# A change to a kernel

A Trainium2 kernel in Tile. Each change is traced through the code before it is run; then its result is given, and at the end why.

## The inputs

From the reference program:

~~~python
D_MODEL = 1024
BATCH = 1
SEQ = 2048
DEPTH = 1
MIX_WIDTH = D_MODEL
SB_WIDTH = D_MODEL // 2
SB_HEADS = 8
SB_HEAD_DIM = SB_WIDTH // SB_HEADS
POOL_WIDTH = MIX_WIDTH - SB_WIDTH
POOL_WINDOWS = (2, 4, 8, 16)
POOL_GROUPS = len(POOL_WINDOWS)
POOL_GROUP_DIM = POOL_WIDTH // POOL_GROUPS
IN_WIDTH = 3 * SB_WIDTH + POOL_WIDTH
D_FF = -(-8 * D_MODEL // (3 * 256)) * 256
Q_BLOCK = 128
N_MOD = 6
EPS = 1e-6
kernel_name = "hybrid_stickbreak_pool_block"
_drawn_inputs = setup_inputs
def setup_inputs(seed: int = 0) -> dict:
    key = jax.random.key(seed)
    ks = jax.random.split(key, 16)
    f32 = jnp.float32
    def nrm(k, shape, fan_in):
        return jax.random.normal(k, shape, f32) * fan_in ** -0.5
    def gain(k):
        return 1.0 + 0.05 * jax.random.normal(k, (DEPTH, D_MODEL), f32)
    return {
        "x": jax.random.normal(ks[0], (BATCH, SEQ, D_MODEL), f32),
        "c": jax.random.normal(ks[1], (BATCH, D_MODEL), f32),
        "w_cond": nrm(ks[2], (DEPTH, D_MODEL, N_MOD * D_MODEL), D_MODEL),
        "b_cond": 0.01 * jax.random.normal(ks[3], (DEPTH, N_MOD * D_MODEL), f32),
        "g_mix_pre": gain(ks[4]),
        "g_mix_post": gain(ks[5]),
        "w_in": nrm(ks[6], (DEPTH, D_MODEL, IN_WIDTH), D_MODEL),
        "w_pool": nrm(ks[7], (DEPTH, POOL_GROUPS, POOL_GROUP_DIM, POOL_GROUP_DIM), POOL_GROUP_DIM),
        "pool_scale": 1.0 + 0.1 * jax.random.normal(ks[8], (DEPTH, POOL_WIDTH), f32),
        "w_out": nrm(ks[9], (DEPTH, MIX_WIDTH, D_MODEL), MIX_WIDTH),
        "g_ffn_pre": gain(ks[10]),
        "g_ffn_post": gain(ks[11]),
        "w_gate": nrm(ks[12], (DEPTH, D_MODEL, D_FF), D_MODEL),
        "w_up": nrm(ks[13], (DEPTH, D_MODEL, D_FF), D_MODEL),
        "w_down": nrm(ks[14], (DEPTH, D_FF, D_MODEL), D_FF),
    }
def setup_inputs(seed=0):
    import zlib
    import numpy as np
    out = dict(_drawn_inputs(seed))
    spreads = {}
    factors = {'b_cond': 3.724}
    for name, (base, spread) in spreads.items():
        noise = np.random.default_rng([zlib.crc32(name.encode()), seed]).standard_normal(out[name].shape)
        drawn = base * np.exp(spread * noise) if base else spread * noise
        out[name] = __import__('jax').numpy.asarray(drawn.astype(out[name].dtype))
    for name, factor in factors.items():
        out[name] = (out[name] * factor).astype(out[name].dtype)
    return out
~~~

## The kernel

This version passes the check below. Parts that the changes do not touch are left out, as marked.

~~~python
import itertools
from contextlib import ExitStack
import concourse.bass as bass
import concourse.tile as tile
from concourse import mybir
from concourse.masks import make_identity
from concourse._compat import with_exitstack
F32 = mybir.dt.float32
F32R = mybir.dt.float32r
AF = mybir.ActivationFunctionType
ALU = mybir.AluOpType
ET = mybir.EngineType
# ... lines 13 to 40 left out
def block_kernel(ctx, tc, x, c, w_cond, b_cond, g_mix_pre, g_mix_post, w_in, w_pool,
# ... lines 42 to 44 left out
    of = out[0]
# ... lines 46 to 61 left out
    def open_pool(stack, name, bufs=1, side=None):
# ... lines 63 to 92 left out
    def rstd_of(pool, ss, name):
        v = pool.tile([P, 1], F32, tag="rs_v", bufs=2, name=f"{name}_v")
        nc.vector.tensor_scalar(v, ss, 1.0 / D, EPS, ALU.mult, ALU.add)
# ... lines 96 to 98 left out
    def modulated_t(pool, new_ps, xs, a, b, name):
        for half in range(2):
# ... lines 101 to 104 left out
            h32 = ft("tr", f"{name}_h{half}", (P, 4, P)) if pool is fx else pool.tile([P, 4, P], F32, tag="h32", bufs=4, name=f"{name}_h{half}")
            for j in range(4):
# ... lines 107 to 110 left out
                else:
                    nc.vector.tensor_scalar(h32[:, j, :], pt[:, j * P:(j + 1) * P],
                                            a[:, kc:kc + 1], b[:, kc:kc + 1], ALU.mult, ALU.add)
# ... lines 114 to 117 left out
    psp = ctx.enter_context(tc.tile_pool(name="ps1", bufs=2, space=PSUM, reuse_waits="tile"))
    c1 = open_pool(ph1, "c1")
    wst = open_pool(ph1, "wst", bufs=2)
    up = open_pool(ph1, "up")
# ... lines 122 to 140 left out
    nc.gpsimd.affine_select(out=neg32, in_=neg32, compare_op=ALU.is_gt, fill=NEG, base=0,
# ... lines 142 to 151 left out
    wsp = open_pool(hts, "wsp", bufs=2, side="right")
# ... lines 153 to 177 left out
    def cond_step(acc, kc, wc):
        if kc == 0:
            nc.vector.tensor_scalar_mul(acc, wc, cs[:, 0:1])
        else:
            nc.vector.scalar_tensor_tensor(acc, wc, cs[:, kc:kc + 1], acc, ALU.mult, ALU.add)
# ... lines 183 to 186 left out
    def column_part(acc, part, dst):
# ... lines 188 to 191 left out
        nc.vector.tensor_tensor(dst, ps[:, 0:KC], colv[:, part * KC:(part + 1) * KC], ALU.add)
    def plus_one_times(dst, g0):
        nc.vector.scalar_tensor_tensor(dst, dst, 1.0, colv[:, g0:g0 + KC], ALU.add, ALU.mult)
# ... lines 195 to 210 left out
    def cond_sums(part, acc):
# ... lines 212 to 214 left out
        for kc in range(KC):
            while ahead_wc and len(coming_wc) <= 4:
                p, k = ahead_wc.pop(0)
                coming_wc.append(cond_load(p, k, new_wc(f"wc{p}_{k}") if k < 6 else spare[:, k - 6]))
            wc = coming_wc.pop(0)
            if kc < 6:
                cond_step(acc, kc, wc)
            else:
                nc.scalar.mul(wc, wc, cs[:, kc:kc + 1])
                other = wc if kc == 6 else other
                if kc == 7:
                    nc.gpsimd.tensor_tensor(wc, wc, other, ALU.add)
                    last_sum[part] = wc
            if kc == 0 and part in (2, 5):
                nc.vector.tensor_tensor(acc[0:1, :], acc[0:1, :], b, ALU.add)
            yield
    def cond_end(part, acc):
        yield
        yield
        nc.vector.tensor_tensor(acc, acc, last_sum.pop(part), ALU.add)
        for _ in range(1 if part in (2, 5) else 6):
            yield
        if part in (2, 5):
            yield from gate_part(acc, part, *((g_mix_post, gmd) if part == 2 else (g_ffn_post, gfd)))
        else:
            column_part(acc, part, mods["bf" if part == 3 else "af"])
            if part == 4:
                plus_one_times(mods["af"], 56)
    def rest_of_cond():
        end = iter(())
        for part in (2, 3, 4, 5):
            acc = new_acc(part)
            for _ in cond_sums(part, acc):
                next(end, None)
                yield
            for _ in end:
                pass
            end = cond_end(part, acc)
        for _ in end:
            yield
    def normed_rows(tb, j, xs=None):
        t0 = tb * TB + j * P
        xt = tokp.tile([P, D], F32, tag="xt", name=f"xt{tb}_{j}")
        ss = tokp.tile([P, 1], F32, tag="ss", name=f"ss{tb}_{j}")
        if xs is None:
            xs = tokp.tile([P, D], F32, tag="xs", name=f"xs{tb}_{j}")
            nc.sync.dma_start(xt, xf[t0:t0 + P, :])
            nc.scalar.activation(xs, xt, AF.Square, accum_out=ss)
        else:
            nc.scalar.activation(xt, xs, AF.Square, accum_out=ss)
            xt = xs
        r = rstd_of(tokp, ss, f"x{tb}_{j}")
        if tb == 1:
            return lambda: nc.scalar.mul(xs, xt, r) if j % 2 else nc.vector.tensor_scalar_mul(xs, xt, r)
        nc.vector.tensor_scalar_mul(xs, xt, r)
        return xs
    def tokens(tb, k, cols=slice(0, TB)):
        if tb == 1:
            both = ht[1][k // HK]
            return both[:, 0, k % HK, cols], both[:, 1, k % HK, cols]
        return ht[tb][0][:, k, cols], ht[tb][1][:, k, cols]
    def new_tokens(tb):
        pool = {0: ha, 2: hb, 3: ha}[tb]
        ht[tb] = (pool.tile([P, KC, TB], F32R, tag="hi", name=f"hth{tb}"),
                  pool.tile([P, KC, TB], F32R, tag="lo", name=f"htl{tb}"))
    def put_tokens(tb, j, xs):
        hi, lo = ht[tb]
        cols = slice(j * P, (j + 1) * P)
        for kcs, h32 in modulated_t(tokp, t_ps, xs, mods["am"], mods["bm"], f"x{tb}_{j}"):
            eng = nc.gpsimd if kcs.start == 0 else nc.vector
            def low(h=hi[:, kcs, cols], l=lo[:, kcs, cols], src=h32, eng=eng):
                nc.scalar.copy(h, src)
                eng.tensor_tensor(l, src, raw(h), ALU.subtract)
            lows.append(low)
            if len(lows) > 1:
                lows.pop(0)()
            yield
        if j == 3:
            lows.pop(0)()
    def token_ops(tb):
        new_tokens(tb)
        xs = normed_rows(tb, 0)
        yield
        for j in range(4):
            nxt = normed_rows(tb, j + 1) if j < 3 else None
            yield from put_tokens(tb, j, xs)
            xs = nxt
    def store_qk(tb, ps, dst, name):
        pool, tag, bufs = (tokp, "e", 2) if tb < 2 else (wst, "e", 1)
# ... lines 304 to 309 stand in the diff
        m = None
        if tb > 1:
            m = up.tile([P, TB], F32, tag="um", name=f"um{g}_{tb}")
        def take():
            if m is None:
                nc.scalar.copy(u[:, 16:], ps)
            else:
                nc.scalar.mul(u[:, 16:], ps, 1.0 / win)
                nc.scalar.copy(m, ps)
            if tb == 2:
                nc.scalar.mul(u[:, 0:16], halo[g], 1.0 / win)
            else:
                nc.gpsimd.tensor_copy(u[:, 0:16], halo[g])
            nc.gpsimd.tensor_copy(halo[g], u[:, TB:TB + 16])
        yield take
        prev, step, ahead, n = u, 1, 1, 0
        while step < win:
            cur = up.tile([P, 16 + TB], F32, tag=f"us{n % 2}", name=f"us{g}_{tb}_{step}")
            yield lambda: (nc.gpsimd if attending else nc.vector).tensor_tensor(cur[:, ahead:], prev[:, ahead:],
                                                  prev[:, ahead - step:16 + TB - step], ALU.add)
            prev, step, ahead, n = cur, 2 * step, ahead + 2 * step, n + 1
        if m is None:
            m = up.tile([P, TB], F32, tag="um", name=f"um{g}_{tb}")
        def mean():
            if tb > 1:
                nc.gpsimd.tensor_tensor(m, prev[:, 16:], m, ALU.subtract)
                nc.sync.dma_start(mtd[tb][4 + g], m)
                return
            nc.vector.scalar_tensor_tensor(m, prev[:, 16:], 1.0 / win, u[:, 16:], ALU.mult, ALU.subtract)
            if tb == 0:
                first = up.tile([P, 16], F32, tag="uf", name=f"uf{g}")
                nc.vector.tensor_tensor(first[:, 0:win], prev[:, 16:16 + win], rcnt[:, 0:win], ALU.mult)
                nc.vector.tensor_tensor(m[:, 0:win], first[:, 0:win], u[:, 16:16 + win], ALU.subtract)
# ... lines 343 to 348 stand in the diff
            urgent.pop(0)()
        elif small:
            op = next(small[0], None)
            if op is None:
                small.pop(0)
                run_small()
            else:
                op()
    base = {"q": 0, "k": SBW, "u": 3 * SBW}
    def chunk_load(chunk, th, pair=None):
        kind, m = chunk
        nm = f"w{kind}{m}_{th}"
        w32 = wst.tile([P, KC, P], F32, tag="w32", name=f"{nm}_32")
        n0 = base[kind] + m * P
        nc.sync.dma_start(w32, rows(w_in)[:, :, n0:n0 + P])
        return (w32, *(pair or (wsp.tile([P, KC, P], F32R, tag="wh", name=f"{nm}_h"),
                                wsp.tile([P, KC, P], F32R, tag="wl", name=f"{nm}_l"))))
    def chunk_split(c, part):
        ks = slice(2 * part, 2 * part + 2)
        split(c[1][:, ks, :], c[2][:, ks, :], c[0][:, ks, :], nc.gpsimd)
    def pieces(th, chunks, tasks, loaded):
        loaded = dict(enumerate(loaded))
        todo = {}
        for n in {n: 0 for n, _ in tasks if n not in loaded}:
            at = KC * [n for n, _ in tasks].index(n)
            todo.setdefault(at + LOAD_AT[th], []).append((n, None))
            for part in range(4):
                todo.setdefault(at + SPLIT_AT[th][part], []).append((n, part))
        for at in sorted(at for at in todo if at < 0):
            for n, part in todo[at]:
                loaded[n] = chunk_load(chunks[n], th)
        for i, (n, tb) in enumerate(tasks):
            kind, m = chunks[n]
            ps = mm_ps(f"{kind}{m}_{tb}", attending)
            for k in range(KC):
                if k == 0 and th and todo.get(KC * i, [(0, 0)])[0][1] is None:
                    loaded[todo[KC * i][0][0]] = chunk_load(chunks[todo[KC * i][0][0]], th)
                    todo[KC * i].pop(0)
                w = loaded[n]
                mm3(ps, [((w[1][:, k, :], w[2][:, k, :]), tokens(tb, k))],
                    first=k == 0, last=k == KC - 1)
                for c, part in todo.get(KC * i + k, ()):
                    if part is None:
                        loaded[c] = chunk_load(chunks[c], th)
                    else:
# ... lines 394 to 400 stand in the diff
    def take_chunk(chunk, tb, ps):
        kind, m = chunk
        if kind == "u":
            ops = pool_ops(tb, ps, m)
            urgent.append(next(ops))
            small.append(ops)
        else:
            urgent.append(lambda: store_qk(tb, ps, (qd if kind == "q" else kd)[m], f"{kind}{m}"))
    def v_pieces(wvs, pool):
        for tb in (1, 0, 2, 3):
            for j in range(4):
                ps = mm_ps(f"v{tb}_{j}")
                cols = slice(j * P, (j + 1) * P)
                for k in range(KC):
                    mm3(ps, [(tokens(tb, k, cols), (wvs[0][:, k, :], wvs[1][:, k, :]))],
                        first=k == 0, last=k == KC - 1)
                    if k == KC - 1:
                        urgent.append(lambda a=(tb, j, ps, pool): store_v(*a))
                    run_small()
                    yield
    def store_v(tb, j, ps, pool):
        ve = tokp.tile([P, HEADS, 2, DH], F32R, tag="e", bufs=2, name=f"ve{tb}_{j}")
        split(ve[:, :, 0, :], ve[:, :, 1, :], ps.rearrange("p (h d) -> p h d", d=DH))
        nc.sync.dma_start(vd[tb][j * P:(j + 1) * P], raw(ve.rearrange("p h l d -> p h (l d)")))
    def drain_small():
        while small or urgent:
            run_small()
    def weave(main, sides):
        done = [0] * len(sides)
        for n, _ in enumerate(main):
            for i, (ops, first, every) in enumerate(sides):
                if n >= first + done[i] * every:
                    done[i] += 1
                    next(ops, None)
        for ops, _, _ in sides:
            for _ in ops:
                pass
    chunks = [("q", 0), ("k", 0), ("q", 1), ("u", 0), ("k", 1), ("u", 1), ("q", 2), ("u", 2), ("k", 2),
              ("u", 3), ("q", 3), ("k", 3)]
    early = [hb.tile([P, 4, D], F32, tag=tag, name=f"early_{tag}") for tag in ("hi", "lo")]
    for g in range(NG):
        nc.gpsimd.memset(halo[g], 0.0)
    new_tokens(0)
    turned = hc.tile([P, KC, TB], F32, tag="hi", name="turned")
    wcs = hc.tile([P, 4, 2, TB], F32, tag="lo", name="wcs")
    loaded = []
    def row_load(tb, j):
        t0 = tb * TB + j * P
        nc.sync.dma_start(early[tb][:, j, :], xf[t0:t0 + P, :])
        return early[tb][:, j, :]
    ready = [row_load(0, j) for j in range(4)]
    for j in range(4):
        normed_rows(0, j, ready[j])
    acc0 = new_acc(0)
    sums = [z_ps("am")]
    row = cond.tile([1, TB], F32, tag="brow", bufs=1, name="am_row")
    acc1 = cond.tile([P, D], F32, tag="acc", bufs=2, name="acc1")[:, 0:TB]
    halves = [slice(half * TB, (half + 1) * TB) for half in range(2)]
    def turn_rows(j):
        for half in range(2):
            pt = t_ps(f"x0_{j}_pt{half}")
            for k in range(4):
                nc.tensor.transpose(pt[:, k * P:(k + 1) * P], ready[j][:, (4 * half + k) * P:(4 * half + k + 1) * P], ident)
            dst = turned[:, 4 * half:4 * half + 4, j * P:(j + 1) * P]
            src = pt.rearrange("p (k t) -> p k t", t=P)
            if half:
                nc.scalar.copy(dst, src)
            else:
                nc.vector.tensor_copy(dst, src)
    def sums_load(half, pair):
        two = wcs[:, pair]
        nc.sync.dma_start(two, wc_rows[:, 2 * pair:2 * pair + 2, halves[half]])
        wc = cond.tile([P, 2, TB], F32, tag="wc", bufs=4, name=f"wc1_{half}_{pair}")
        nc.sync.dma_start(wc, wc_rows[:, 2 * pair:2 * pair + 2, D + half * TB:D + (half + 1) * TB])
        return two, wc
    def sums_step(half, pair, two, wc):
        for kk in range(2):
            kc = 2 * pair + kk
            cond_step(acc0[:, halves[half]], kc, two[:, kk])
            if not half or kk:
# ... lines 481 to 483 left out
    def sums_end(half):
# ... lines 485 to 495 left out
        nc.vector.tensor_tensor(bm, ps[:, KC + 4 * half:KC + 4 * half + 4], colv[:, ks], ALU.add)
        nc.vector.tensor_tensor(am, ps[:, ks], colv[:, KC + 4 * half:KC + 4 * half + 4], ALU.add)
        nc.vector.scalar_tensor_tensor(am, am, 1.0, colv[:, 48 + 4 * half:52 + 4 * half], ALU.add, ALU.mult)
    def modulate(tb, kc, src):
# ... lines 500 to 503 left out
        nc.vector.tensor_scalar(h32, src, a, b, ALU.mult, ALU.add)
# ... lines 505 to 515 left out
    def first_products(n, tb, *ks):
        if (n, tb) not in first_ps:
            first_ps[n, tb] = first_banks.get((n, tb), z_ps)(f"first{n}_{tb}")
# ... lines 519 to 526 left out
        if ks[-1] == KC - 1:
            take_chunk(chunks[n], tb, ps)
# ... lines 529 to 532 left out
    loaded += [chunk_load(chunks[n], 0) for n in range(2)]
    early1 = [row_load(1, j) for j in range(4)]
    coming = [sums_load(1, pair) for pair in range(2)]
    loaded.append(chunk_load(chunks[2], 0, [tokp.tile([P, KC, P], F32R, tag="xs", name=f"third{n}") for n in "hl"]))
# ... lines 537 to 581 left out
    loaded.append(chunk_load(chunks[3], 0, [tokp.tile([P, KC, P], F32R, tag="xt", name=f"fourth{n}") for n in "hl"]))
    for ks in ((4, 5), (6, 7)):
        for n in range(3):
# ... lines 585 to 587 left out
            run_small()
    spare = hc.tile([P, 4, D], F32, tag="hi", name="spare")
    rest = rest_of_cond()
    for n in range(3):
        for ks in ((4, 5), (6, 7)):
            first_products(n, 1, *ks)
            run_small()
# ... lines 595 to 597 left out
    tasks = [(n, tb) for n in range(3, len(chunks)) for tb in range(2)]
# ... lines 599 to 615 left out
    weave(pieces(0, chunks, tasks, loaded),
          [(rest, 0, 3.2), (v_weight_ops(), 112, 1.6)])
    drain_small()
# ... lines 619 to 632 left out
        w32 = hc.tile([P, KC, TB], F32, tag="hi", name="wo32")
# ... lines 634 to 670 left out
    drain_small()
    pro.close()
    att = open_pool(ph1, "att", bufs=2)
    qkp = open_pool(ph1, "qk", bufs=2)
    kv = {}
    def block_loads(h, tb):
        hp, j = h // 2, h % 2
        r = slice(j * DH, (j + 1) * DH)
        kt = qkp.tile([P, TB], F32R, tag="kt", bufs=6, name=f"kt{h}_{tb}")
        vt = att.tile([P, 4, P], F32R, tag="vt", bufs=6, name=f"vt{h}_{tb}")
        kv[h, tb] = kt, vt
        qt = qkp.tile([P, 2, TB], F32R, tag="qt", name=f"qt{h}_{tb}")
        for l in range(2):
            half = slice(l * DH, (l + 1) * DH)
            nc.sync.dma_start(raw(qt[half]), qd[hp][tb][:, r, :].rearrange("l d t -> d l t"))
            nc.sync.dma_start(raw(kt[half]), kd[hp][tb][l, r, :])
        nc.sync.dma_start(raw(vt), vd[tb][:, h, :].rearrange("(b p) e -> p b e", p=P))
        return qt
    qts, carries, avs, wss = {}, {}, {}, {}
    scans = []
    def weights_step(u, i):
        h, tb, sc = u
        diag = sc == tb
        kt, qt = kv[h, sc][0], qts[h, tb]
        L = (i + 1) * P if diag else TB
        nm = f"{h}_{tb}_{sc}_{i}"
        z = z_ps(f"z{nm}")
        keys = kt[:, 0:L]
        nc.tensor.matmul(z[:, 0:L], qt[:, 0, i * P:(i + 1) * P], keys, start=True, stop=False)
        nc.tensor.matmul(z[:, 0:L], qt[:, 1, i * P:(i + 1) * P], keys, start=False, stop=not diag)
        if diag:
            nc.tensor.matmul(z[:, i * P:L], ident_r, neg_r, start=False, stop=True)
        sg = att.tile([P, TB], F32, tag="sg", bufs=5, name=f"sg{nm}")
        nc.scalar.activation(sg[:, 0:L], z[:, 0:L], AF.Sigmoid, scale=0.125)
        pr = att.tile([P, TB + 1], F32, tag="pr", bufs=PRB, name=f"pr{nm}")
        nc.scalar.activation(pr[:, 0:L], z[:, 0:L], AF.Sigmoid, scale=-0.125)
        scans.append((u, i, pr, sg, L, nm))
    def scan_step(u, i, pr, sg, L, nm):
        diag = u[1] == u[2]
        carry = carries.pop(i, None)
        if carry is None:
            nc.gpsimd.memset(pr[:, L:L + 1], 1.0)
        else:
            nc.gpsimd.tensor_copy(pr[:, L:L + 1], carry)
        nc.vector.tensor_tensor_scan(pr[:, 0:L][:, ::-1], pr[:, 0:L][:, ::-1], idle[:, 0:L],
                                     one if carry is None else carry, ALU.mult, ALU.bypass)
        if u[2]:
            carries[i] = att.tile([P, 1], F32, tag=f"carry{i}", bufs=2, name=f"carry{nm}")
            nc.gpsimd.tensor_copy(carries[i], pr[:, 0:1])
        w = att.tile([P, TB], F32, tag="w", bufs=OFF + 4, name=f"w{nm}")
        nc.gpsimd.tensor_tensor(w[:, 0:L], sg[:, 0:L], pr[:, 1:L + 1], ALU.mult)
        wss.setdefault(u, []).append(w)
    def turn_step(u, b):
        h, tb, sc = u
        i0 = b if sc == tb else 0
        lo0 = i0 * P
        nm = f"{h}_{tb}_{sc}_{b}"
        wt = t_ps(f"wt{nm}")
        for i in range(i0, 4):
            nc.tensor.transpose(wt[:, i * P:(i + 1) * P], wss[u][i][:, b * P:(b + 1) * P], ident)
        wh = att.tile([P, TB], F32R, tag="wth", bufs=4, name=f"wth{nm}")
        wl = att.tile([P, TB], F32R, tag="wtl", bufs=4, name=f"wtl{nm}")
        split(wh[:, lo0:], wl[:, lo0:], wt[:, lo0:])
        return wh, wl, lo0
    def values_step(u, b, wh, wl, lo0):
        h, tb, sc = u
        hp, j = h // 2, h % 2
        first = sc == tb and b == 0
        last = sc == 0 and b == 3
        if first:
            avs[h, tb] = av_ps(f"av{h}_{tb}")
        av = avs[h, tb]
        vb = kv[h, sc][1][:, b, :]
        nc.tensor.matmul(av[:, lo0:], vb, wh[:, lo0:], start=first, stop=False)
        nc.tensor.matmul(av[:, lo0:], vb, wl[:, lo0:], start=False, stop=last)
        if last:
            end = (h, tb) == (HEADS - 1, NTB - 1)
            o1 = (up if end else wsp).tile([P, TB], F32, tag="um" if end else "o1", bufs=1, name=f"o1_{h}_{tb}")
            nc.scalar.copy(o1, av)
            for part, dst in enumerate((mtd, mld)):
                (nc.scalar if end else nc.sync).dma_start(dst[tb][hp, j * DH:(j + 1) * DH, :], o1[part * DH:(part + 1) * DH])
# ... lines 752 to 777 stand in the diff
    attending = True
    idle = psum("z2", 1, "idle")
    nc.vector.memset(idle, 0.0)
    z_ps, t_ps, av_ps, mm_only = bank_cycle(*('z0', 'z1')), bank_cycle(*('w0', 'w1', 'a1')), bank_cycle(*('a0',)), bank_cycle(*('mm',))
    steps = [(u, i) for u in units for i in range(4)]
    def wo_load():
        nonlocal wo_next
        for l in range(2):
            nc.sync.dma_start(raw(wo[wo_next][l]), wod[wo_next][l])
        wo_next += 1
    SEQUENCE = [sb * NT // 2 + half * 4 + i for sb in range(2) for i in range(4) for half in range(2)]
    mixed = {}
    f_ps = bank_cycle("z0", "z1", "z2", "mm", "w0", "w1", "a0", "a1")
    def mix_load(T):
        tb, cols = T // 4, slice((T % 4) * P, (T % 4 + 1) * P)
        m32 = (wst if T in SEQUENCE[:2] else op0).tile([P, KC, P], F32, tag="w32", name=f"m32_{T}")
        nc.sync.dma_start(m32, mtd[tb][:, :, cols].rearrange("k p t -> p k t"))
        if T in SEQUENCE[:2]:
            if not l32s:
                both = wst.tile([P, 2, TB], F32R, tag="e", bufs=1, name="l32s")
                l32s.extend(raw(both[:, n]).rearrange("p (k t) -> p k t", k=HK) for n in range(2))
            l32 = l32s.pop(0)
        else:
            l32 = wsp.tile([P, HK, P], F32, tag="o1", bufs=1, name=f"l32_{T}")
        nc.sync.dma_start(l32, mld[tb][:, :, cols].rearrange("k p t -> p k t"))
        return T, m32, l32
    def mix_add(T, m32, l32):
        nc.gpsimd.tensor_tensor(m32[:, 0:HK], m32[:, 0:HK], l32, ALU.add)
        return T, m32
    def mix_split(T, m32):
        mh = wsp.tile([P, KC, P], F32R, tag="wh", name=f"mh_{T}")
        ml = wsp.tile([P, KC, P], F32R, tag="wl", name=f"ml_{T}")
        for half in range(2):
            ks = slice(4 * half, 4 * half + 4)
            split(mh[:, ks], ml[:, ks], m32[:, ks])
        return T, mh, ml
    def mix_products(T, mh, ml):
        pss = []
        for nh in range(2):
            cs2 = slice(nh * TB, (nh + 1) * TB)
            pss.append(f_ps(f"mix{T}_{nh}"))
            for k in range(KC):
                mm3(pss[nh], [((mh[:, k, :], ml[:, k, :]), (wo[k][0][:, cs2], wo[k][1][:, cs2]))],
                    first=k == 0, last=k == KC - 1)
                yield
        mixed[T] = pss
    FIRST_LOADS = (len(steps) - 14, len(steps) - 10)
    FIRST_SPLITS = (len(steps) - 3, len(steps) + 2)
    FIRST_ADDS = (len(steps) - 6, len(steps) - 1)
    PER_STEP = 3
    firsts, products, l32s = [], [], []
    def mix_pieces(count):
        while products and count:
            if next(products[0], 0) == 0:
                products.pop(0)
            else:
                count -= 1
    waiting = []
    spent = 0.0
    for n in range(len(steps) + OFF):
        late_values = len(waiting) > LAG and waiting[0][0][1] == waiting[0][0][2] and waiting[0][1] == 0
        if len(waiting) > LAG and not late_values:
            values_step(*waiting.pop(0))
        if n < len(steps):
            u, i = steps[n]
            if i == 0:
                unit_loads(u)
            weights_step(u, i)
            spent += 2.5 if u[1] == u[2] else 4.0
        if len(scans) > 1 or n >= len(steps) and scans:
            scan_step(*scans.pop(0))
        if n >= OFF:
            u, b = steps[n - OFF]
            waiting.append((u, b, *turn_step(u, b)))
        if late_values:
            values_step(*waiting.pop(0))
        goal = START + (N_PIECES - START) * spent / (4 * sum(area[:END]))
        while fill is not None and taken < goal:
# ... lines 856 to 861 stand in the diff
                          for tag in ("hi", "lo"))
                wo.extend((hi[:, k, :], lo[:, k, :]) for k in range(4))
        if wo_next < len(wo):
            wo_load()
        if n in FIRST_LOADS:
            firsts.append(mix_load(SEQUENCE[FIRST_LOADS.index(n)]))
        if n in FIRST_SPLITS:
            products.append(mix_products(*mix_split(*firsts.pop(0))))
        if n in FIRST_ADDS:
            firsts[0] = mix_add(*firsts[0])
        if n >= len(steps):
            mix_pieces(PER_STEP)
    for a in waiting:
# ... lines 875 to 880 stand in the diff
    SBT = S // 2
    NTS = SBT // P
    HF = NF // 2
    used = [0]
    def operand(name):
        used[0] += 1
        pool = fx if fx is not None and used[0] % (RB + 1) == 0 else ring
        return [pool.tile([P, TB], F32R, tag=f"w{n}", bufs=1 if pool is fx else RB, name=f"{name}_{n}") for n in "hl"]
    def new_ops(pool, sb, names):
        return {n: (pool.tile([P, HK, TB], F32R, tag=f"{n}h", bufs=1, name=f"{n}h{sb}"),
                    pool.tile([P, HK, TB], F32R, tag=f"{n}l", bufs=1, name=f"{n}l{sb}")) for n in names}
    EARLY = ("b11", "b21", "t2", "t3")
    LATE = ("t1", "t4", "b22")
    def put(ops, n, cols, src, low=nc.vector):
        split(ops[n][0][:, :, cols], ops[n][1][:, :, cols], src, low)
    h2st, b22st = ExitStack(), ExitStack()
    ops = new_ops(open_pool(h2st, "ops0"), 0, EARLY)
    op2st = ExitStack()
    op = open_pool(op2st, "op2", bufs=2)
    op0 = open_pool(op2st, "op0")
    gm = op.tile([P, D], F32, tag="gm", bufs=1, name="gm")
    nc.sync.dma_start(gm, gmd)
    def after_mix(T):
        pss = mixed.pop(T)
        xt = op.tile([P, D], F32, tag="xt", name=f"xr{T}")
        nc.sync.dma_start(xt, xf[T * P:(T + 1) * P, :])
        ss = op.tile([P, 2], F32, tag="ss", name=f"mss{T}")
        x1 = op.tile([P, D], F32, tag="x1", name=f"x1_{T}")
        halves = [slice(nh * TB, (nh + 1) * TB) for nh in range(2)]
        for nh in range(2):
            nc.scalar.activation(x1[:, halves[nh]], pss[nh], AF.Square, accum_out=ss[:, nh:nh + 1])
        nc.vector.tensor_tensor(ss[:, 0:1], ss[:, 0:1], ss[:, 1:2], ALU.add)
        r = rstd_of(op, ss[:, 0:1], f"mr{T}")
        for nh in range(2):
            nc.vector.scalar_tensor_tensor(x1[:, halves[nh]], pss[nh], r, gm[:, halves[nh]], ALU.mult, ALU.mult)
            if T != SEQUENCE[-1]:
                nc.gpsimd.tensor_tensor(x1[:, halves[nh]], x1[:, halves[nh]], xt[:, halves[nh]], ALU.add)
        if T != SEQUENCE[-1]:
            nc.sync.dma_start(x1d[T], x1)
        return xt, x1
    def ffn_rows(T, xt, x1):
        if T == SEQUENCE[-1]:
            nc.gpsimd.tensor_tensor(x1, x1, xt, ALU.add)
            nc.sync.dma_start(x1d[T], x1)
        s2 = op.tile([P, 1], F32, tag="s2", name=f"s2_{T}")
        nc.scalar.activation(xt, x1, AF.Square, accum_out=s2)
        r2 = rstd_of(op, s2, f"fr{T}")
        xs = ft("gf", f"x1s{T}", (P, D)) if T == SEQUENCE[-1] else xt
        nc.vector.tensor_scalar_mul(xs, x1, r2)
        return xs
    held_rows = {}
    def put_h2(T, xs, pool=None):
        i, second = T % NTS % HK, T % NTS >= HK
        cols = slice(i * P, (i + 1) * P)
        for kcs, h32 in modulated_t(pool or op, f_ps, xs, mods["af"], mods["bf"], f"f{T}"):
            nc.sync.dma_start(h2d[T][:, kcs, :], h32)
            if T >= NTS:
                continue
            low_k = kcs.start == 0
            if not second:
                n = "b11" if low_k else "b21"
                put(ops, n, cols, h32)
                held_rows[n] = h32
            elif low_k:
                held_rows["b12"] = h32
            else:
                t3, t2 = held_rows["b12"], held_rows["b11"]
                nc.vector.tensor_tensor(t3, h32, t3, ALU.subtract)
                put(ops, "t3", cols, t3)
                nc.vector.tensor_tensor(t2, t3, t2, ALU.add)
                put(ops, "t2", cols, t2)
                for n, t in (("t1", h32), ("t4", held_rows["b21"])):
                    nc.gpsimd.tensor_tensor(t, t, t2, ALU.subtract)
                    nc.sync.dma_start(lated[n][i], t)
    steps = []
    class Step:
        def __init__(self, pairs, split, mm, take=()):
            self.pairs, self.split, self.mm, self.take, self.ahead = pairs, split, mm, list(take), []
    def quarters(w32):
        return [w32[i][:, k:k + HK, :].rearrange("p k n -> p (k n)") for i in (0, 1) for k in (0, HK)]
    def matrix(kind, src, sb, j, take):
# ... lines 962 to 966 left out
                w32 = ring.tile([P, 2, KC, P], F32, tag="w32", bufs=1, name=f"{name}_32")
# ... lines 968 to 976 left out
        def s1():
            nc.gpsimd.tensor_tensor(st["s1"], st["s1"], st["a22"], ALU.add)
# ... lines 979 to 984 left out
        def plus(tag, ps, rest):
            t = ft("tr" if turn_back else tag, f"{tag}{name}")
            nc.vector.tensor_tensor(t, ps, rest, ALU.add)
# ... lines 988 to 1022 left out
    def gate_up(sb, j):
        ss = {}
        def take_gate(i, tb, ps, rest):
            s = ss[i, tb] = ft("s", f"s{sb}_{j}_{i}{tb}")
            nc.vector.tensor_tensor(s, ps, rest, ALU.add)
# ... lines 1028 to 1030 left out
        def take_up(i, tb, ps, rest):
            s = ss[i, tb]
            u = ft("cu", f"cu{sb}_{j}_{i}{tb}")
            nc.vector.tensor_tensor(u, ps, rest, ALU.add)
# ... lines 1035 to 1040 left out
            def sums():
                for n, t, x, y, op in (("s3", s3, a11, s, ALU.subtract), ("s1", s, s, a22, ALU.add),
# ... lines 1043 to 1053 left out
        if sb == 0 and j > 0:
            for i, at in [(j - 1, {HF - 2: 7, HF - 1: 1}.get(j, 10))] + [(j, 9)] * (j == HF - 1):
# ... lines 1056 to 1058 left out
    def combine(eng, b11, b12, b21, b22):
        for n, t, x, y, op in (("t3", b12, b22, b12, ALU.subtract), ("t2", b11, b12, b11, ALU.add),
# ... lines 1061 to 1082 left out
    def late_operands():
        slots = ["tr"] * 4 + ["gs"] * 3 + ["u4"] + ["s"] * 4
# ... lines 1085 to 1092 left out
        def puts():
# ... lines 1094 to 1099 left out
            put_h2(*late.pop(0), fx)
# ... lines 1101 to 1119 left out
    def down(sb, dn):
        st = {}
        slots = ["s"] * 4 + ["u2", "u2", "u3", "u3"]
        wd_rows = w_down.rearrange("(i j p) n -> i p j n", p=P, i=2)
        quads = []
        def start():
# ... lines 1126 to 1128 left out
            for n in ("v", "u"):
                st[n] = [ft(slots.pop(0), f"y{sb}_{n}{i}") for i in range(HK)]
# ... lines 1131 to 1133 left out
        def phase(n, a, b, parts, held=0):
# ... lines 1135 to 1146 left out
                        t = ring.tile([P, 4, TB], F32, tag="w32", bufs=1, name=f"g{name}")
# ... lines 1148 to 1203 left out
        def add(t, ps, rest):
            nc.vector.tensor_tensor(t, ps, rest, ALU.add)
# ... lines 1206 to 1219 left out
        def norm(row):
            r = st["ss"][:, row, 0:1]
            nc.vector.tensor_tensor(r, r, st["ss"][:, row, 1:2], ALU.add)
            nc.vector.tensor_scalar(r, r, 1.0 / D, EPS, ALU.mult, ALU.add)
            nc.gpsimd.tensor_tensor(r, r, mhalf, ALU.pow)
        def finish(row, c):
# ... lines 1226 to 1228 left out
            for half in (1, 0):
                if half or sb and row == HK - 1:
                    nc.vector.scalar_tensor_tensor(c[half], c[half], r, x1[half], ALU.mult, ALU.add)
                else:
                    nc.scalar.mul(c[half], c[half], r)
                    nc.gpsimd.tensor_tensor(c[half], c[half], x1[half], ALU.add)
                nc.sync.dma_start(of[T * P:(T + 1) * P, half * TB:(half + 1) * TB], c[half])
        def first_half(row, ps, rest):
            c = st["c", row] = row_tile("gs", "c", row)
            add(c, ps, rest)
# ... lines 1239 to 1251 left out
        def p6(i, ps):
            add(st["u"][i], ps, st["u"][i])
        def p7(i, ps):
            add(st["v"][i], ps, st["u"][i])
# ... lines 1256 to 1262 left out
        def p4(i, ps):
            add(st["v"][i], ps, st["v"][i])
# ... lines 1265 to 1308 left out
    steps, ops1_at = halves()
    ahead = {}
    for n, s in enumerate(steps):
# ... lines 1312 to 1314 left out
    def split_up_to(n):
        nonlocal split_to
        while split_to < len(steps) and sum(s.pairs for s in steps[n:split_to + 1]) <= PAIRS:
            steps[split_to].split()
            split_to += 1
    late = []
    def produce(T):
        nonlocal fx, split_to
        if T == SEQUENCE[-1]:
            ahead[-1].pop(0)()
            while split_to < 2:
                steps[split_to].split()
# ... lines 1327 to 1330 left out
        if T == SEQUENCE[-1]:
# ... lines 1332 to 1338 left out
            ahead[-1].pop(3)()
            ops.update(new_ops(open_pool(b22st, "opsr", side="right"), 0, LATE[2:]))
    for n, T in enumerate(SEQUENCE[:-1]):
        late.append((T, ffn_rows(T, *after_mix(T))))
        produce(SEQUENCE[n + 1])
        if len(late) > 1:
            put_h2(*late.pop(0))
# ... lines 1346 to 1348 left out
    def end_of_rows(n):
        if n == 0:
            put_h2(*late.pop(0))
# ... lines 1352 to 1357 left out
    for do in ahead.pop(-1):
        do()
    for n, s in enumerate(steps):
        for do in ahead.get(n, []):
# ... lines 1362 to 1365 left out
        for do in takes.pop(n, []):
# ... lines 1367 to 1369 left out
        if slow:
            if next(slow[0], 0) == 0:
                slow.pop()
        elif side is not None and (n < HF or n % 4) and next(side, 0) == 0:
# ... lines 1374 to 1399 left out
~~~

## The check

Each version is built for the chip and then run in the instruction-level simulator with its race detector on. The run must end, and the outputs must be finite and agree with the reference within bounds. A version can fail by a data race, a semaphore race, a deadlock, NaN or inf, wrong values, a read of memory that it has not written, or a refusal by the build. The simulator fills memory that was never written with NaN and refuses most reads of bytes that still belong to an earlier tile. Tile gives a tile its slot at its first write; tiles of one tag take their slots in the order in which the code first writes them, while other ready work may be reordered; a deadlock over slots is found when the kernel is built. The race detector takes semaphore waits and drains, with what follows from them, as order. Queue order serves between TensorE's matmuls and transposes, except in the row-tile case below; on another engine it does not order a compute instruction's write after an earlier compute instruction's read, whatever the distance. It also counts as data races, when nothing orders them, two engines on one PSUM bank and 32-partition quadrant, reads included; two matmuls from different row tiles of one tiling mode into one bank and quadrant; and two Pool instructions in which different Q7 cores both read or both write the same 16 partitions, the cores being counted from each operand's start partition. A wait on an engine's compute instruction covers its earlier compute instructions. Most reads of SBUF or PSUM bytes last written under another tensor's name are refused, padding included.

## Change 1, to the kernel above

~~~diff
--- before.py
+++ after.py
@@ -304,6 +304,7 @@
         both = pool.tile([P, 2, TB], F32R, tag=tag, bufs=bufs, name=f"{name}_{tb}")
         split(both[:, 0], both[:, 1], ps)
         nc.sync.dma_start(dst[tb].rearrange("l p t -> p l t"), raw(both))
+        stored.add((name[0], int(name[1]), tb))
     def pool_ops(tb, ps, g):
         win = 2 << g
         u = up.tile([P, 16 + TB], F32, tag="u", name=f"u{g}_{tb}")
@@ -343,6 +344,7 @@
             nc.sync.dma_start(mtd[tb][4 + g], m)
         yield mean
     small, urgent = [], []
+    stored = set()
     attending = False
     def run_small():
         if urgent:
@@ -394,7 +396,10 @@
                         chunk_split(loaded[c], part)
                 if k == KC - 1:
                     take_chunk(chunks[n], tb, ps)
-                run_small()
+                if not attending:
+                    run_small()
+                elif urgent:
+                    urgent.pop(0)()
                 yield
             if th == 1:
                 yield
@@ -752,26 +757,27 @@
     def unit_loads(u):
         h, tb, sc = u
         if sc == tb:
+            assert tb < 2 or {("q", h // 2, tb), ("k", h // 2, tb)} <= stored
             qts[h, tb] = block_loads(h, tb)
     chunks = []
     for hp in range(4):
         chunks += [("q", hp), ("k", hp)]
-        chunks += [("u", g) for g in {1: (0, 1), 3: (2, 3)}.get(hp, ())]
+        chunks += [("u", g) for g in {1: (0,), 2: (1,), 3: (2, 3)}.get(hp, ())]
     def fillers():
         yield from pieces(1, chunks, tasks, [first_filler])
-        while small or urgent:
-            run_small()
-            yield
+        while urgent:
+            urgent.pop(0)()
     tasks = [(n, tb) for n in range(len(chunks) - 2) for tb in (2, 3)]
     tasks += [(n, tb) for tb in (2, 3) for n in (len(chunks) - 2, len(chunks) - 1)]
     fill = fillers()
-    N_PIECES = 9 * 2 * len(chunks) + 10
+    N_PIECES = 9 * 2 * len(chunks) + 1
     units = [(h, tb, sc) for h in range(HEADS) for tb in range(NTB) for sc in range(tb, -1, -1)]
     area = [2.5 if tb == sc else 4.0 for _, tb, sc in units]
     wo, wo_next = [], 0
-    HB_FREE = N_PIECES - 10 - 18 + 1
-    END = 78
+    HB_FREE = N_PIECES - 18
+    END = 79
     START = 34
+    POOL_EVERY = 2
     for _ in range(START):
         next(fill)
     taken = START
@@ -856,6 +862,8 @@
             taken += 1
             if next(fill, 0) == 0:
                 fill = None
+        if small and (n > len(steps) if fill is None and len(small) == 1 else n % POOL_EVERY == 0):
+            run_small()
         for pool, here in ((hb, not wo and taken >= HB_FREE), (ha, len(wo) == 4 and fill is None)):
             if here:
                 hi, lo = (pool.tile([P, 4, D], F32R, tag=tag, name=f"wo_{pool.name}{tag}")
@@ -875,6 +883,7 @@
         values_step(*a)
         mix_pieces(PER_STEP)
     mix_pieces(4 * KC)
+    drain_small()
     order.close()
     ph1.close()
     ring = open_pool(ctx, "ring", bufs=RB)
~~~

### Trace

**1. The hunks.**
- `store_qk` adds `(name[0], int(name[1]), tb)` to a Python set. No buffer is touched.
- `stored = set()` stands beside `small, urgent`.
- `pieces`: while `attending`, only an `urgent` entry is popped; `small` is left alone.
- `unit_loads` asserts that q and k are stored for tb 2 and 3. Chunk `("u", 1)` moves from after k1 to after k2. `fillers` no longer drains `small`. `N_PIECES` is 9·2·12+1 = 217, `HB_FREE` is 199, `END` is 79, and `POOL_EVERY` is 2.
- The step loop runs one small op on some steps. This affects tags `u`, `um`, `us0`, `us1` of `up` (one buffer each), `halo` and `mtd`.
- `drain_small()` is called before `order.close()`.

**2. Does the piece count agree with the generator?** Tasks are 10·2+4 = 24. Each gives 8 yields plus the extra one under `if th == 1`, so 216. `while urgent: urgent.pop(0)()` has no yield, so call 217 returns the default 0 and sets `fill = None`. That matches `N_PIECES`. Task t owns pieces 9t+1 to 9t+9, and its `take_chunk` falls at piece 9t+8. The old `HB_FREE` was 226−10−18+1 = 199, so its value is unchanged. The last tb 2 task is 21, pieces 190 to 198; at 199 every product reading `ht[2]` in `hb` has been emitted.

**3. Does `fill` end, and in time for `wo`?** One head's area is 4·2.5+6·4 = 34, so all 80 units give 272 and the first 79 give 268; the divisor is 1072. `spent` is 1068 at n=314, where goal = 34+183·1068/1072 = 216.3, so the loop goes on from 216 and ends the generator there. `wo` gains its `ha` half at n=314; `wo_load` issues `wo[4]` to `wo[7]` at n=314 to 317. `mix_pieces` first runs at n=320 and reads from `wo[0]`. The `hb` half began near n=281. Every wo load is emitted before the products that read it.

**4. Can the assertion fire?** `take_chunk` appends one entry and the next statement pops it, with `attending` either way, so a store is emitted in the piece that finishes its sum. `unit_loads` at step n sees the pieces up to step n−1.
- Head 0: k0 tb 2 at piece 26, inside START=34. k0 tb 3 at 35; unit (0,3,3) starts with goal 34+183·78/1072 = 47.3.
- Head 2: k1 is chunk 3, pieces 62 and 71; (2,2,2) starts at goal 86.6.
- Head 4: k2 is now chunk 6, pieces 116 and 125; goals are 133 and 140.
- Head 6: k3 is chunk 9, pieces 170 and 179; goals are 179.4 (so 180 taken) and 186.6.

Names are `f"{kind}{m}"`, and m equals `h // 2` for the head pair. All four pairs hold, with the narrowest margin nine pieces or so. Loads from `qd` and `kd` therefore still follow their stores in the code.

**5. Can a new `u` or `um` be first written before the old group's readers are emitted?** `take` writes `u` and `m`, each with one slot. A group g needs g+1 adds and a mean: 2, 3, 4 or 5 small ops. The pace is at most 4·183/1072 = 0.683 pieces per step, so nine pieces between takes span at least 13 steps, hence at least six even n. That covers five ops.

The last groups by number:
- u3 tb 2 is taken at piece 197, which needs spent > 949, so n=279. Its five ops fall at 280 to 288; the exhausted generator goes at 290.
- u2 tb 3 is taken at piece 206, n=296. The small op follows the filler loop in the same step: 296, 298, 300 and the mean at 302; popped at 304.
- u3 tb 3 is taken at piece 215, n=311 (spent 1056, goal 214.3). Its first add is at n=312.

No take overtakes an earlier group's mean.

**6. What happens to the last group after n=314?** `fill is None and len(small) == 1` holds, so the condition is `n > len(steps)`. Ops resume at 321, 322 and 323, with the mean at 324 if the loop reaches it. OFF is in left-out lines, but `turn_step` for b=0 of a diagonal unit reads `wss[u][3]`, whose scan comes at offset 4, so OFF is at least 4 and the loop reaches at least n=323. Anything left goes to `drain_small()`, before `ph1.close()` releases `up`.

**7. `um` is also taken by the final `o1`. Is that a cycle?** The last `values_step` is in `for a in waiting`, after the loop. For OFF of 5 or more the mean is already emitted, and `o1` waits for its `mtd` store. For OFF of 4 the mean is emitted after `nc.scalar.copy(o1, av)`. Then o1 waits for the release of m, which needs the Pool mean and a sync DMA. The mean reads `prev` and `m`; both come from work that does not need o1, so no ring closes: first writes in tag `um` are still m, then o1, and other ready work may go ahead.

**8. Is a late `mtd[3][7]` read early?** `FIRST_LOADS` reads at n=306 and 310 take `SEQUENCE[:2]` = T 0 and 4, tb 0 and 1. T in tb 3 belongs to sb=1, and the printed code calls for no other load before the drain. Each mean is thus emitted first.

**9. Values and closures.** `run_small` calls `op()` right after `next`, so the lambda's `cur`, `ahead` and `step` are current. `halo[g]` still sees tb 2 before tb 3 for every g. `u` pieces begin only after START, so `attending` is true and the adds run on Pool, SBUF only, over the full partition span. Each is a full-width Pool add whose operands start at partition 0, so each core reads and writes its own 16 partitions; the Trainium skill's page "GPSIMD Engine Reference" gives core k partitions 16k to 16k+15.

**10. Shared tags near the end.** `l32s` uses `wst` tag `e` at n=306; the last `store_qk` was piece 179. `mix_split` at n=317 takes `wh` and `wl` after the last product at piece 215, n=311. The `mm` bank is still evacuated in the piece that ends its sum. No tile or size was added.

**11. Weighing.** No failing line was found. The riskiest access is the tag `um` slot shared by the delayed u3 tb 3 mean and the final `o1`; it is closed by `mean` depending on nothing that o1 holds, and by `drain_small()` standing before `ph1.close()`. What stays unseen is OFF and the builder's slot scheduling. The forecast is a pass.

Verdict before the run: it passes the check (chance of passing: 85 in 100).

### Result

The version passed the check. It also gave the right result on a Trainium2 chip.

## Why change 1 passed

A near version deadlocked:

~~~text
DeadlockException: Deadlock detected!
Tile m32_5_11634 (needed by I-11635, InstDMACopy from kernel.py::800) is waiting for a slot of tag 'w32' of pool 'op0' (bufs=1); all of that tag's slots are held by m32_1_11524.
Tile um3_3_11125 (needed by I-11127, InstTensorCopy from kernel.py::319) is waiting for a slot of tag 'um' of pool 'up' (bufs=1); all of that tag's slots are held by um2_3_10721.
Tile z7_3_0_2_11184 (needed by I-11185, InstMatmult from kernel.py::704) is waiting for a slot of tag 'z0' of pool 'ps1' (bufs=1); all of that tag's slots are held by z7_3_0_0_11132.
[cut]
~~~

From that version to this one:

~~~diff
--- before.py
+++ after.py
@@ -776,7 +776,7 @@
     wo, wo_next = [], 0
     HB_FREE = N_PIECES - 18
-    END = 80
+    END = 79
     START = 34
-    POOL_EVERY = 3
+    POOL_EVERY = 2
     for _ in range(START):
         next(fill)
@@ -863,5 +863,5 @@
             if next(fill, 0) == 0:
                 fill = None
-        if small and (n % POOL_EVERY == 0 if n < len(steps) - 18 else n > len(steps)):
+        if small and (n > len(steps) if fill is None and len(small) == 1 else n % POOL_EVERY == 0):
             run_small()
         for pool, here in ((hb, not wo and taken >= HB_FREE), (ha, len(wo) == 4 and fill is None)):
~~~

The easiest place to break is tag `um`, with one slot in `up`. In `take`, `nc.scalar.copy(m, ps)` first writes group 3's `m` for tb 3. It needs the slot that `um2_3` keeps until `mean` reads it and its DMA to `mtd` ends.

The near version ran small ops on `n % POOL_EVERY == 0` only while `n < len(steps) - 18`, that is below 302, then none before 321. With `END = 80` and `POOL_EVERY = 3`, u2 of tb 3 is taken at n=300. One add goes out there; two adds and the mean wait for 321. u3 of tb 3 is taken at n=315. The message names that pair: `um3_3` waits on `um2_3`. Its other waits, `z7_3_0_2` and `m32_5`, are likely consequences; the printed part is cut.

The passing line holds ops back only when `fill is None and len(small) == 1`, so only the last group is delayed. The adds go out at 296, 298 and 300, the mean at 302, and the next take comes at 311. By these counts, `END = 79` and `POOL_EVERY = 2` under the old condition would still leave that mean unissued (not run).

The rule is from the code and message: where a one-slot tile's last reader would stand behind the next tile's first write, by data or by a fixed engine order, it must be issued before that write.

The trace in hindsight. The forecast was right. Step 5 decided it: mean of u2 tb 3 at 302, next `um` take at 311; both recount.

False: step 3, "near n=281": `taken >= HB_FREE` needs 199 taken, so spent above 960.7, first met at n=283 (962). False: step 4, "nine pieces or so": k3 of tb 3 is stored at piece 179 and 187 are taken before (6,3,3), a margin of eight.

Step 7 rested on the unseen `OFF`. Its claim for `OFF` of 4, that "no ring closes", is unproved: `o1` would be written before the mean is issued, the pattern in which the near version deadlocked. That case was not run. The pass settles only that the actual `OFF` works.

To carry over. When the readers of a one-slot tile are postponed to later steps, compute for each consecutive pair of groups the step that issues the last reader and the step that first writes the next tile, including any interval in which the postponed ops are paused.
